# Two-layer trunk of differential attention, gated recurrence and mixture of experts

A Trainium2 kernel in raw Bass, and a series of changes to it. Each change is traced through the code, then its result is given.

The kernel runs two layers over 256 tokens of width 1024: differential attention in the first, a gated recurrence in the second, each followed by a shared expert and 64 routed experts taken two at a time. SP issues the weight loads into two `stream` slots and four expert slots, PE does the transposes and matmuls, and ACT and DVE empty PSUM and do the elementwise work. For each expert pair, PE gathers token rows, computes gate and up into bank 5, turns the hidden rows, computes the two `down` halves into banks 5 and 7, and scatters the results into accumulators in banks 0 to 3. Every order between engines comes from explicit semaphores whose counts grow through the run. Unrolled steps and `Fori` loops compute the awaited counts from the pair number.

## The inputs

The reference program's inputs, by name, type and shape:

~~~text
x: float32 [1, 256, 1024]
attn_w_in: float32 [1, 1024, 3072]
attn_w_out: float32 [1, 1024, 1024]
attn_lambda: float32 [1, 4, 64]
attn_subln: float32 [1, 128]
hgrn_w_in: float32 [1, 1024, 4096]
hgrn_w_out: float32 [1, 1024, 1024]
hgrn_lower_bounds: float32 [2, 1024]
hgrn_norm: float32 [1, 128]
moe_router: float32 [2, 1024, 64]
moe_router_bias: float32 [2, 64]
moe_w_gate_up: float32 [2, 64, 1024, 512]
moe_w_down: float32 [2, 64, 256, 1024]
shared_w_gate_up: float32 [2, 1024, 512]
shared_w_down: float32 [2, 256, 1024]
ln_gain: float32 [2, 2, 1024]
ln_bias: float32 [2, 2, 1024]
~~~

## The kernel

This version passes the check below. Parts that the changes do not touch are left out, as marked.

~~~python
import math
from contextlib import ExitStack
import numpy as np
import concourse.bass as bass
from concourse import mybir
ALU = mybir.AluOpType
ACT = mybir.ActivationFunctionType
AX = mybir.AxisListType.X
F32 = mybir.dt.float32
F32R = mybir.dt.float32r
I32 = mybir.dt.int32
P = 128
SEQ, D = 256, 1024
TT = SEQ // P
J = D // P
DEPTH = 2
CHUNK = 64
BANK = 512
HALVES = D // BANK
HEADS = 8
SUB = 64
ROT = SUB // 4
RH = ROT // 2
ROPE_THETA = 500000.0
NE, NG, TOPG, TOPK = 64, 8, 4, 8
GE = NE // NG
FF = D // 4
FT = FF // P
SLOTS = 64
PAIRS = NE // 2
RESIDUAL_AT = 8
SHARED_AT = 20
BLOCKS = SEQ // SLOTS
EXTRA = NE * (BLOCKS - 1)
OVF = SEQ * TOPK // SLOTS
ROUTED_SCALE = 2.5
ALPHA = (2 * DEPTH) ** 0.25
EPS = 1e-5
BIG = 3.0e38
FORGET_MIN = 1e-19
LEVELS = [128, 64, 32, 16, 8, 4, 2, 1]
NO_SLOT = 999.0
LAMBDA_INIT = 0.8 - 0.6 * math.exp(-0.3 * 0)
CONST_WIDTHS = dict(ident=P, before=P, ones=P, cos=TT * RH, sin=TT * RH, amask=P + SEQ,
# ... lines 45 to 49 left out
CONSTS = _at
COMPACT = [m for m in LEVELS if m < 32] + [0]
def constants():
    c = np.zeros((P, CONSTS), np.float32)
    def put(name, value):
        a, b = CONST_AT[name]
        c[:, a:b] = value
# ... lines 57 to 82 left out
ITEMS = []
# ... lines 84 to 89 left out
ITEM = {item: k for k, item in enumerate(ITEMS)}
ATTN_COLUMNS = [0, 1024, 2048, 512, 1536, 2560]
HGRN_COLUMNS = [2048, 1024, 1536, 0, 512, 2560, 3072, 3584]
TURN_BANK = [4, 5, 4, 5, 0, 1, 2, 3]
def unit_bank(n):
    return n % 4 if n < 4 or n >= 12 else 6 + n % 2
def level_bank(i):
    return [4, 6, 4, 5, 6, 7, 4, 5, 6][i]
def build_trunk(nc, x_in, attn_w_in, attn_w_out, attn_lambda, attn_subln, hgrn_w_in, hgrn_w_out,
# ... lines 99 to 101 left out
    def sb(name, shape, dt=F32):
        return ctx.enter_context(nc.sbuf_tensor(name, shape, dt))
    def sem(name):
        return ctx.enter_context(nc.semaphore(name))
    with ctx:
# ... lines 107 to 126 left out
        ps = ctx.enter_context(nc.psum_tensor("ps", [P, 8, BANK], F32))
        def const(name, width=None):
            a, b = CONST_AT[name]
            return cst[:, a:b]
        ident = const("ident")
        GU, DN = J * 2 * FF, FT * D
        def gate_up_of(slot):
            w = w_gu[:, slot, :] if slot < 2 else odd[:, (slot - 2) * GU:(slot - 1) * GU]
            return w
        def down_of(slot):
            return w_dn[:, slot, :] if slot < 2 else odd[:, 2 * GU + (slot - 2) * DN:2 * GU + (slot - 1) * DN]
        def part(tensor, at, *shape):
            v = tensor[:, at:at + int(np.prod(shape))]
            names = "abcd"[:len(shape)]
            return v.rearrange(f"p ({' '.join(names)}) -> p {' '.join(names)}", **dict(zip(names, shape))) if len(shape) > 1 else v
# ... lines 142 to 186 left out
        lb_rest = small[:, 162:170]
        lb_low = small[:, 170:178]
        c01 = part(small, 178, HEADS, 1)
        lb_sum = small[:, 186:194]
        lb_max = small[:, 194:202]
        norm_h = small[:, 202:203]
        lam_row = part(work, 4608, 4, SUB)
        lam_prod = part(work, 4864, 2, SUB)
        lb_raw = work[:, 5120:5120 + P]
        ln_in, ident_in, const_in, x_loaded, vec_in = sem("ln_in"), sem("ident_in"), sem("const_in"), sem("x_loaded"), sem("vec_in")
        router_in, bias_in = sem("router_in"), sem("bias_in")
        stream_in = [sem("stream_in0"), sem("stream_in1")]
        gu_in = [sem(f"gu_in{s}") for s in range(4)]
        dn_in = [sem(f"dn_in{s}") for s in range(4)]
        out_stored = sem("out_stored")
        x_ready, x_split = sem("x_ready"), sem("x_split")
        xT_ps, xT_act, xT_dve = sem("xT_ps"), sem("xT_act"), sem("xT_dve")
        proj_ps, proj_ev = sem("proj_ps"), sem("proj_ev")
        rope_ok, turn_ps, turn_act, turn_dve = sem("rope_ok"), sem("turn_ps"), sem("turn_act"), sem("turn_dve")
        sc_ps, nmax_ok, probs_ok, diff_ok = sem("sc_ps"), sem("nmax_ok"), sem("probs_ok"), sem("diff_ok")
        dT_ps, dT_ev, pv_ps, o_ev = sem("dT_ps"), sem("dT_ev"), sem("pv_ps"), sem("o_ev")
        lam_a, lam_b, lam_ok = sem("lam_a"), sem("lam_b"), sem("lam_ok")
        ms_ok, root_ok, on_ok = sem("ms_ok"), sem("root_ok"), sem("on_ok")
# ... lines 210 to 226 left out
        OV = [{n: sem(f"o{layer}_{n}") for n in ("gu_in", "dn_in", "pick", "xps", "xev", "gups", "silu", "hid", "tps", "tev", "dps", "yhi", "ylo", "done")}
              for layer in range(DEPTH)]
        block = ctx.enter_context(nc.Block())
        def rows(w):
            return w.rearrange("(p j) n -> p j n", j=J)
        def expert_gu(layer, e):
            w = moe_w_gate_up[layer]
            w = w[e] if isinstance(e, int) else w[bass.ds(e, 1)].rearrange("a d n -> (a d) n")
            return w.rearrange("(p j) n -> p (j n)", j=J)
        def expert_dn(layer, e):
            w = moe_w_down[layer]
            w = w[e] if isinstance(e, int) else w[bass.ds(e, 1)].rearrange("a d n -> (a d) n")
            return w.rearrange("(p j) n -> p (j n)", j=FT)
        def last_use(k):
            name, layer, c = ITEMS[k]
            return {"in": (proj_ps, 12 * layer + 2 * c + 2), "out": (outp_ps, 4 * layer + 2 * c + 2),
                    "ln": (x_ready, 4 * layer + 2 * c + 2), "sgu": (sh_ps, TT * (layer + 1)), "sdn": (sdn_ps, layer + 1)}[name]
        @block.sync
        def _(sp):
            def load_item(k):
                name, layer, c = ITEMS[k]
                if k >= 2:
                    sp.wait_ge(*last_use(k - 2))
                buf = stream[:, k % 2, :]
                if name == "in":
                    w, col = (attn_w_in, ATTN_COLUMNS[c]) if layer == 0 else (hgrn_w_in, HGRN_COLUMNS[c])
                    dst, src = buf.rearrange("p (j n) -> p j n", j=J), rows(w[0])[:, :, col:col + BANK]
                elif name == "out":
                    w = attn_w_out if layer == 0 else hgrn_w_out
                    dst = buf.rearrange("p (h n) -> p h n", h=HEADS)
                    src = w[0].rearrange("(h p) n -> p h n", p=P)[:, :, c * BANK:(c + 1) * BANK]
                elif name == "ln":
                    for i, v in enumerate((ln_gain, ln_bias)):
                        sp.dma_start(buf[:, i * D:(i + 1) * D], v[layer, c:c + 1, :].broadcast_to([P, D])).then_inc(stream_in[k % 2], 16)
                    return
                elif name == "sgu":
                    dst, src = buf, shared_w_gate_up[layer].rearrange("(p j) n -> p (j n)", j=J)
                else:
                    dst, src = buf[:, 0:DN], shared_w_down[layer].rearrange("(p j) n -> p (j n)", j=FT)
                sp.dma_start(dst, src).then_inc(stream_in[k % 2], 16)
            def load_pair(layer, p, e, u, parts=(0, 1), down_parts=(0, 1)):
                g = layer * PAIRS + p
                if not isinstance(g, int) or g >= 2:
                    sp.wait_ge(gu_ps, g - 1)
                for i in parts:
                    sp.dma_start(gate_up_of(2 * u + i), expert_gu(layer, e + i)).then_inc(gu_in[2 * u + i], 16)
                if not isinstance(g, int) or g >= 2:
                    sp.wait_ge(dn_ps, 2 * g - 2)
                for i in down_parts:
                    sp.dma_start(down_of(2 * u + i), expert_dn(layer, e + i)).then_inc(dn_in[2 * u + i], 16)
            sp.dma_start(cst[:, 0:P], consts[:, 0:P]).then_inc(ident_in, 16)
            for tt in range(TT):
                sp.dma_start(x[:, tt, :], x_in[0, tt * P:(tt + 1) * P, :]).then_inc(x_loaded, 16)
            load_item(0)
            sp.dma_start(cst[:, P:], consts[:, P:]).then_inc(const_in, 16)
            sp.dma_start(lam_row, attn_lambda.rearrange("a l s -> a (l s)").broadcast_to([P, 4 * SUB]).rearrange("p (l s) -> p l s", l=4)).then_inc(vec_in, 16)
            sp.dma_start(head_gain, attn_subln.rearrange("a n -> n a")).then_inc(vec_in, 16)
            sp.dma_start(norm_h, hgrn_norm.rearrange("a n -> n a")).then_inc(vec_in, 16)
            sp.dma_start(lb_raw[0:DEPTH * HEADS, :], hgrn_lower_bounds.rearrange("a (h p) -> (a h) p", p=P)).then_inc(vec_in, 16)
            load_item(1)
            for i, v in enumerate((ln_gain, ln_bias)):
                sp.dma_start(ln_first[:, i * D:(i + 1) * D], v[0, 0:1, :].broadcast_to([P, D])).then_inc(ln_in, 16)
            sp.dma_start(masks[:], level_masks).then_inc(const_in, 16)
            k = 2
            for layer in range(DEPTH):
                if layer == 1:
                    sp.wait_ge(moe_ps, layer)
                    sp.wait_ge(route_ok, layer)
                sp.dma_start(w_router[:], rows(moe_router[layer])).then_inc(router_in, 16)
                sp.dma_start(bias_row[:], moe_router_bias[layer:layer + 1, :].broadcast_to([P, NE])).then_inc(bias_in, 16)
                prefetch_at = ITEM["out", 0, 0] if layer == 0 else k
                while ITEMS[k] != ("ln", layer, 1):
                    if k == prefetch_at:
                        load_pair(layer, 0, 0, 0, down_parts=(0, 1)[:2 - layer])
                    load_item(k)
                    k += 1
                    if ITEMS[k] == ("out", 1, 1):
                        sp.wait_ge(lev_ps, 6)
                        load_pair(1, 0, 0, 0, parts=(), down_parts=(1,))
                    if ITEMS[k] == ("sdn", layer, 0):
                        sp.wait_ge(x_ready, 4 * layer + 2)
                        load_pair(layer, 1, 2, 1)
                        sp.dma_start(stream[:, k % 2, :], expert_gu(layer, 4)).then_inc(gu_in[0], 16)
                        load_pair(layer, 2, 4, 0, parts=(1,))
                        load_pair(layer, 3, 6, 1)
                        sp.wait_ge(gu_ps, layer * PAIRS + 3)
                with sp.Fori(2, PAIRS // 2) as it:
                    for u in range(2):
                        load_pair(layer, it * 2 + u, it * 4 + 2 * u, u)
                load_item(k)
                k += 1
                s = OV[layer]
                sp.wait_ge(ovf_ok, layer + 1)
                n = sp.value_load(ovf_list[0:1, 0:1], min_val=0, max_val=OVF - 1)
                with sp.If(n > 0):
                    sp.wait_ge(dn_ps, 2 * PAIRS * (layer + 1))
                    with sp.Fori(0, n) as i:
                        e = sp.value_load(ovf_list[0:1, bass.ds(i + 1, 1)], min_val=0, max_val=NE - 1)
                        sp.wait_ge(s["done"], i + 1)
                        sp.dma_start(gate_up_of(0), expert_gu(layer, e)).then_inc(s["gu_in"], 16)
                        sp.dma_start(down_of(0), expert_dn(layer, e)).then_inc(s["dn_in"], 16)
                with sp.Else():
                    sp.nop()
                if layer == 0:
# ... lines 331 to 336 left out
        @block.tensor
        def _(pe):
            def item(name, layer, c):
                k = ITEM[name, layer, c]
                n = sum(2 if ITEMS[i][0] == "ln" else 1 for i in range(k % 2, k + 1, 2))
                pe.wait_ge(stream_in[k % 2], 16 * n)
                return stream[:, k % 2, :]
            def turn_x(b, tt):
                if b == 0:
                    pe.wait_ge(x_loaded, 16 * TT)
                else:
                    pe.wait_ge(x_ready, 2 * (b - 1) + tt + 1)
                for j in range(J):
                    t = pe.transpose(ps[:, 2 * tt + j // 4, (j % 4) * P:(j % 4 + 1) * P],
                                     x[:, tt, j:D:J], ident)
                t.then_inc(xT_ps, 1)
            def xT_wait(b, tt):
                pe.wait_ge(xT_act, 2 * b + tt + 1)
                if b == 0 or tt == 1:
                    pe.wait_ge(xT_dve, b + tt + 1)
            def rows_unit(w, tt, n, js=range(J)):
                if n >= 4 and js[0] == 0:
                    pe.wait_ge(proj_ev, n - 3 if n >= 12 else max(n - 1, 4))
                for j in js:
                    t = pe.matmul(ps[:, unit_bank(n), :], xT[:, j, tt * P:(tt + 1) * P], w[:, j, :],
                                  start=(j == 0), stop=(j == J - 1))
                if js[-1] == J - 1:
                    t.then_inc(proj_ps, 1)
# ... lines 365 to 373 left out
            def turn_heads(o, tt, hh, bank):
                for i in range(4):
                    h = 4 * hh + i
                    t = pe.transpose(ps[:, bank, i * P:(i + 1) * P], o[:, tt, h * P:(h + 1) * P], ident)
                t.then_inc(oT_ps, 1)
            def out_unit(layer, c, tt, heads):
                w = item("out", layer, c).rearrange("p (h n) -> p h n", h=HEADS)
                for h in heads:
                    t = pe.matmul(ps[:, tt * HALVES + c, :], oT[:, h, tt * P:(tt + 1) * P], w[:, h, :],
                                  start=(h == 0), stop=(h == HEADS - 1))
                if heads[-1] == HEADS - 1:
                    t.then_inc(outp_ps, 1)
            pe.wait_ge(ident_in, 16)
            for tt in range(TT):
                turn_x(0, tt)
            for tt in range(TT):
                xT_wait(0, tt)
            def unit(n):
                rows_unit(item("in", 0, n // 2).rearrange("p (j n) -> p j n", j=J), n % 2, n)
            def turn(r):
                group, src = r // 4, (q_tok if r % 4 < 2 else k_tok)
                pe.wait_ge(rope_ok, r // 2 + 1)
                if r in (2, 3):
                    pe.wait_ge(turn_act if r == 2 else turn_dve, 1)
                if r == 4:
                    pe.wait_ge(probs_ok, 4)
                for i in range(2):
                    for tt in range(TT):
                        h = 4 * group + 2 * (r % 2) + i
                        t = pe.transpose(ps[:, TURN_BANK[r], (i * TT + tt) * P:(i * TT + tt + 1) * P],
                                         src[:, tt, h * P:(h + 1) * P], ident)
                t.then_inc(turn_ps, 1)
# ... lines 406 to 423 left out
            def turn_diff(h):
                pe.wait_ge(diff_ok, h + 1)
                if h:
                    pe.wait_ge(dT_ev, h)
                for i in range(3):
                    t = pe.transpose(ps[:, 4, i * P:(i + 1) * P], diff[:, h % 2, i * P:(i + 1) * P], ident)
                t.then_inc(dT_ps, 1)
            def values(h):
                pe.wait_ge(dT_ev, h + 1)
                pe.wait_ge(proj_ev, 6 if h < 4 else 12)
                if h >= 2:
                    pe.wait_ge(o_ev, h - 1)
                v, dT, a = v_tok[:, :, h * P:(h + 1) * P], diffT[:, h % 2, :], SEQ * (h % 2)
                pe.matmul(ps[:, 5, a:a + P], dT[:, 0:P], v[:, 0, :], start=True, stop=True)
                pe.matmul(ps[:, 5, a + P:a + SEQ], dT[:, P:2 * P], v[:, 0, :], start=True, stop=False)
                pe.matmul(ps[:, 5, a + P:a + SEQ], dT[:, 2 * P:3 * P], v[:, 1, :], start=False, stop=True)\
                  .then_inc(pv_ps, 1)
            unit(0)
            pe.wait_ge(vec_in, 64)
            pe.transpose(ps[:, 6, 0:DEPTH * HEADS], lb_raw[0:DEPTH * HEADS, :], ident[0:DEPTH * HEADS, 0:DEPTH * HEADS])\
              .then_inc(lb_ps, 1)
            for n in range(1, 4):
                unit(n)
            turn(0)
            turn(1)
            unit(4)
            turn(2)
            turn(3)
            scores(0)
            scores(1)
# ... lines 454 to 498 left out
            def gather(g, r, bank=4):
                if r == 0:
                    pe.wait_ge(pick_ok, g + 2)
                if bank == 4:
                    pe.wait_ge(xg_ev, 3 * g + r)
                for i in range(2):
                    j = 2 * r + i
                    for n, (tt, half) in enumerate([(tt, half) for tt in range(TT) for half in (x_hi, x_lo)]):
                        t = pe.matmul(ps[:, bank, i * 2 * P:(i + 1) * 2 * P].rearrange("p (u c) -> p u c", u=2),
                                      half[:, tt, j, :], pick[:, :, tt, :], start=(n == 0), stop=(n == 3))
                t.then_inc(xg_ps, 1)
            def turn_pick(g, u, gates, bank=4):
                if not isinstance(g, int) or g % PAIRS:
                    pe.wait_ge(xg_ev, 3 * g + (4, 2)[u])
                for tt in range(TT):
                    pe.transpose(ps[:, bank, tt * P:(tt + 1) * P], pick[:, u, tt, :].bitcast(F32), ident)
                for tt in range(TT):
                    t = pe.matmul(ps[:, bank, SEQ:SEQ + 2], pick[:, u, tt, :].bitcast(F32), gates(tt),
                                  start=(tt == 0), stop=(tt == TT - 1))
                t.then_inc(xg_ps, 1)
            def gate_up(g, u, turn, weights=gate_up_of, rounds=False):
                if not rounds:
                    pe.wait_ge(xg_ev, 3 * g + (4, 1)[u])
                for i in range(2):
                    pe.wait_ge(gu_in[2 * u + i], turn)
                for j in range(J):
                    if rounds and j % 2 == 0:
                        pe.wait_ge(xg_ev, 3 * g + j // 2 + 1)
                    for i in range(2):
                        a, b = i * SLOTS, (i + 1) * SLOTS
                        t = pe.matmul(ps[a:b, 5, :], xg[:, u, j, a:b],
                                      weights(2 * u + i)[:, j * BANK:(j + 1) * BANK],
                                      start=(j == 0), stop=(j == J - 1))
                t.then_inc(gu_ps, 1)
            def turn_hidden(g, u, layer, first):
                pe.wait_ge(hid_ok, g + 1)
                if first:
                    pe.wait_ge(shT_ev, TT * layer + 1)
                for f in range(FT):
                    t = pe.transpose(ps[:, 6, f * P:(f + 1) * P], hid[:, u, f:FF:FT], ident)
                t.then_inc(hidT_ps, 1)
            def down(g, u, half, turn):
                if half == 0:
                    pe.wait_ge(hidT_ev, g + 1)
                    for i in range(2):
                        pe.wait_ge(dn_in[2 * u + i], turn)
                for f in range(FT):
                    for i in range(2):
                        a, b = i * SLOTS, (i + 1) * SLOTS
                        at = f * D + half * BANK
                        t = pe.matmul(ps[a:b, 5 + 2 * half, :], hidT[:, u, f, a:b],
                                      down_of(2 * u + i)[:, at:at + BANK], start=(f == 0), stop=(f == FT - 1))
                t.then_inc(dn_ps, 1)
            def scatter(g, u, half, first=False, last=False):
                pe.wait_ge(ylo_ok, 2 * g + half + 1)
                if half == 0:
                    pe.wait_ge(xg_ev, 3 * g + (5, 3)[u])
                for tt in range(TT):
                    for y in (y_hi, y_lo):
                        pe.matmul(ps[:, tt * HALVES + half, :], place[:, u, tt * P:(tt + 1) * P], y[:, half, :],
                                  start=first and y is y_hi, stop=last and y is y_lo, skip_group_check=True)
            def experts(layer):
                pe.wait_ge(router_in, 16 * (layer + 1))
                for tt in range(TT):
                    turn_x(2 * layer + 1, tt)
                    xT_wait(2 * layer + 1, tt)
                    for j in range(J):
                        t = pe.matmul(ps[:, 4, tt * NE:(tt + 1) * NE], xT[:, j, tt * P:(tt + 1) * P], w_router[:, j, :],
                                      start=(j == 0), stop=(j == J - 1))
                t.then_inc(logit_ps, 1)
                def shared_gate_up(tt, js=range(J)):
                    w = item("sgu", layer, 0)
                    for j in js:
# ... lines 572 to 582 left out
                pe.matmul(count, ones, chosen[:, 0, :], start=True, stop=False)
                pe.matmul(count, ones, chosen[:, 1, :], start=False, stop=True).then_inc(pos_ps, 1)
                shared_gate_up(0, range(J - 2, J))
                pe.wait_ge(x_split, TT * (layer + 1))
                base = layer * PAIRS
                def turn_shared(tt):
                    pe.wait_ge(sh_hid, TT * layer + tt + 1)
                    if tt:
                        pe.wait_ge(hidT_ev, base + SHARED_AT)
                    for f in range(FT):
                        t = pe.transpose(ps[:, 6, BANK // 2 + f * P:BANK // 2 + (f + 1) * P], hid[:, 1, f:FF:FT], ident)
                    t.then_inc(shT_ps, 1)
                def turn_list():
                    pe.wait_ge(ovf_cols_ok, layer + 1)
                    for i in range(2):
                        a = P + NE + i * OVF
                        t = pe.matmul(ps[0:1, 0, a:a + OVF], ovf_cols[:, i:i + 1], ident[:, 0:OVF], start=True, stop=True)
                    t.then_inc(ovf_row_ps, 1)
# ... lines 601 to 610 left out
                def residual():
                    pe.wait_ge(alpha_ok, 2)
                    for tt in range(TT):
                        for half in range(HALVES):
                            for a in (alpha_hi, alpha_lo):
                                for part_ in (x_hi, x_lo):
                                    pe.matmul(ps[:, tt * HALVES + half, :].rearrange("t (p j) -> t p j", j=J), a[:],
                                              part_[:, tt, :, 64 * half:64 * (half + 1)].rearrange("t j p -> t p j"),
                                              start=False, stop=False, skip_group_check=True)
                def gates(e):
                    return lambda tt: gate[:, tt, e:e + 2] if isinstance(e, int) else gate[:, tt, bass.ds(e, 2)]
                def step(p, e, u, turn, last=False, first=False):
                    g = base + p
                    ahead = u == 1 and not last
                    if isinstance(p, int) and p == 2:
                        k = ITEM["sdn", layer, 0]
                        gate_up(g, u, turn, lambda n: gate_up_of(n) if n else stream[:, k % 2, :])
                    else:
                        gate_up(g, u, turn, rounds=first)
                    if first:
                        turn_pick(base, 0, gates(0))
                        turn_list()
                        turn_shared(0)
                    if ahead:
                        gather(g + 1, 0)
                    if not first:
                        scatter(g - 1, 1 - u, 1, first=isinstance(p, int) and p == 1)
                    turn_hidden(g, u, layer, first)
                    if ahead:
                        gather(g + 1, 1)
                    if u == 0:
                        turn_pick(g + 1, 1, gates(e + 2))
                    down(g, u, 0, turn)
                    if ahead:
                        gather(g + 1, 2)
                    down(g, u, 1, turn)
                    if ahead:
                        gather(g + 1, 3)
                    if first:
                        pe.wait_ge(ovf_ok, layer + 1)
                    scatter(g, u, 0, first=first, last=last)
                    if ahead:
                        turn_pick(g + 1, 0, gates(e + 2))
                def steps(a, b):
                    with pe.Fori(a, b) as it:
                        for u in range(2):
                            step(it * 2 + u, it * 4 + 2 * u, u, it * 16 + (first_turn + 16))
                first_turn = 16 * (PAIRS // 2) * layer
                for r in range(4):
                    gather(base, r, bank=(1, 2, 3, 7)[r])
                pe.wait_ge(sh_hid, TT * layer + 1)
                for p in range(4):
                    step(p, 2 * p, p % 2, first_turn + 16 * (p // 2 + 1), first=(p == 0))
                steps(2, RESIDUAL_AT // 2)
                residual()
# ... lines 666 to 675 left out
                with pe.If(n > 0):
                    pe.drain().then_inc(s["done"], 1)
                    with pe.Fori(0, n) as i:
# ... lines 679 to 695 left out
                        pe.wait_ge(s["xev"], i * 3 + 4)
                        pe.wait_ge(s["gu_in"], i * 16 + 16)
                        for j in range(J):
                            t = pe.matmul(ps[:, 5, :], xg[:, 0, j, :], gate_up_of(0)[:, j * BANK:(j + 1) * BANK],
# ... lines 700 to 705 left out
                        pe.wait_ge(s["tev"], i + 1)
                        pe.wait_ge(s["dn_in"], i * 16 + 16)
                        for half in range(HALVES):
                            for f in range(FT):
# ... lines 710 to 724 left out
            for tt in range(TT):
                turn_x(2, tt)
                xT_wait(2, tt)
                rows_unit(item("in", 1, 0).rearrange("p (j n) -> p j n", j=J), tt, 12 + tt)
            n = 14
# ... lines 730 to 734 left out
            def level(i):
                m = LEVELS[i] if i < len(LEVELS) else 0
                if m:
                    pe.wait_ge(lev_ok, i + 1)
                    A = h_A[i % 3]
# ... lines 740 to 765 left out
                t.then_inc(lev_ps, 1)
            def unit(n, js=range(J)):
                rows_unit(item("in", 1, (n - 12) // 2).rearrange("p (j n) -> p j n", j=J), n % 2, n, js)
            for i in range(9):
# ... lines 770 to 783 left out
            def turn_gated(hh, tt):
                pe.wait_ge(on_ok, 2 + 2 * hh + tt + 1)
                turn_heads(h_o, tt, hh, 4 + 2 * tt + hh)
# ... lines 787 to 803 left out
        def _(act):
            links = [0]
            def link(t):
                links[0] += 1
                t.then_inc(act_chain, 1)
                act.wait_ge(act_chain, links[0])
            def f(out_, in_, func=ACT.Copy, **kw):
                return nc.scalar.activation(out_, in_, func, **kw)
            def xT_copy(b, tt):
                act.wait_ge(xT_ps, 2 * b + tt + 1)
                n = 1 if b == 0 or tt == 1 else 2
                f(xT[:, 0:4 * n, tt * P:(tt + 1) * P].rearrange("p (a j) t -> p a j t", a=n),
                  ps[:, 2 * tt:2 * tt + n, :].rearrange("p a (j t) -> p a j t", j=4)).then_inc(xT_act, 1)
            def out_copy(n, tt, hh, bank, gain):
                act.wait_ge(oT_ps, n + 1)
                f(oT[:, 4 * hh:4 * hh + 4, tt * P:(tt + 1) * P], ps[:, bank, :].rearrange("p (h t) -> p h t", h=4),
                  scale=gain).then_inc(oT_ev, 1)
            def layer_norm(n):
                for tt in range(TT):
                    act.wait_ge(ln_var, 2 * n + tt + 1)
                    f(rstd[:, tt:tt + 1], eps_var[:, tt:tt + 1], ACT.Sqrt).then_inc(ln_std, 1)
                    if n < 3:
                        xT_copy(n + 1, tt)
            def split_x(n):
                for tt in range(TT):
                    act.wait_ge(x_ready, 2 * n + tt + 1)
                    f(x_hi[:, tt, :, :], x[:, tt, :].rearrange("t (p j) -> t j p", j=J)).then_inc(xhi_ok, 1)
# ... lines 831 to 836 left out
            def project(n):
                c, tt = n // 2, n % 2
                act.wait_ge(proj_ps, n + 1)
                f(qkv[:, c % 3, tt, (c // 3) * BANK:(c // 3 + 1) * BANK], ps[:, unit_bank(n), :]).then_inc(proj_ev, 1)
            def turned(r):
                act.wait_ge(turn_ps, r + 1)
                h = 4 * (r // 4)
                dst = a_qT if r % 4 < 2 else a_kT
                f(dst[:, h:h + 2, :], ps[:, TURN_BANK[r], :].rearrange("p (h t) -> p h t", h=2)).then_inc(turn_act, 1)
            def soften(h):
                act.wait_ge(nmax_ok, h + 1)
# ... lines 848 to 851 left out
                t.then_inc(probs_ok, 1)
            def weights(h):
                act.wait_ge(dT_ps, h + 1)
                f(diffT[:, h % 2, :], ps[:, 4, 0:P + SEQ]).then_inc(dT_ev, 1)
# ... lines 856 to 862 left out
            def root(hh):
                act.wait_ge(ms_ok, hh + 1)
                v = o_sq.rearrange("p (a h) -> p a h", a=TT)[:, :, 4 * hh:4 * hh + 4]
                r = o_rs.rearrange("p (a h) -> p a h", a=TT)[:, :, 4 * hh:4 * hh + 4]
                f(r, v, ACT.Sqrt).then_inc(root_ok, 1)
            act.wait_ge(const_in, 16)
            f(ident_r, ident).then_inc(mask_ok, 1)
            f(mask_r, const("amask")).then_inc(mask_ok, 1)
# ... lines 871 to 910 left out
            def experts(layer):
# ... lines 912 to 915 left out
                def shared_silu(tt):
                    act.wait_ge(sh_ps, TT * layer + tt + 1)
                    f(silu[:, 1, :], ps[:, 5, 0:FF], ACT.Silu).then_inc(sh_silu, 1)
                def shared_turned(tt):
                    act.wait_ge(shT_ps, TT * layer + tt + 1)
                    f(sh_hidT.rearrange("p (f a c) -> p f a c", f=FT, a=TT)[:, :, tt, :],
                      ps[:, 6, BANK // 2:BANK].rearrange("p (f c) -> p f c", f=FT)).then_inc(shT_ev, 1)
                def gathered(g, r, bank=4):
                    act.wait_ge(xg_ps, 3 * g + r + 1)
                    f(xg[:, :, 2 * r:2 * r + 2, :].rearrange("p u j c -> p j u c"),
                      ps[:, bank, :].rearrange("p (j u c) -> p j u c", j=2, u=2)).then_inc(xg_ev, 1)
                def placed(g, u, bank=4):
                    act.wait_ge(xg_ps, 3 * g + (5, 3)[u])
                    f(place[:, u, :], ps[:, bank, 0:SEQ])
                    f(gate_slot[0:SLOTS, u:u + 1], ps[0:SLOTS, bank, SEQ:SEQ + 1])
                    f(gate_slot[SLOTS:P, u:u + 1], ps[SLOTS:P, bank, SEQ + 1:SEQ + 2]).then_inc(xg_ev, 1)
                def step(p, u, last=False, first=False):
                    g = base + p
                    ahead = u == 1 and not last
                    act.wait_ge(gu_ps, g + 1)
                    f(silu[:, u, :], ps[:, 5, 0:FF], ACT.Silu).then_inc(silu_ok, 1)
                    if first:
                        placed(g, 0)
                        shared_turned(0)
                    if ahead:
                        gathered(g + 1, 0)
                    act.wait_ge(hidT_ps, g + 1)
                    f(hidT[:, u, :, :], ps[:, 6, 0:SEQ].rearrange("p (f c) -> p f c", f=FT)).then_inc(hidT_ev, 1)
                    if ahead:
                        gathered(g + 1, 1)
                    if u == 0:
                        placed(g + 1, 1)
                    for half in range(HALVES):
                        act.wait_ge(dn_ps, 2 * g + half + 1)
                        f(y_hi[:, half, :], ps[:, 5 + 2 * half, :]).then_inc(yhi_ok, 1)
                        if ahead:
                            gathered(g + 1, 2 + half)
                    if ahead:
                        placed(g + 1, 0)
                def steps(a, b):
                    with act.Fori(a, b) as it:
                        for u in range(2):
                            step(it * 2 + u, u)
                shared_silu(0)
                for r in range(4):
                    gathered(base, r, bank=(1, 2, 3, 7)[r])
                step(0, 0, first=True)
                step(1, 1)
                steps(1, SHARED_AT // 2)
                shared_silu(1)
                shared_turned(1)
                steps(SHARED_AT // 2, PAIRS // 2 - 1)
                step(PAIRS - 2, 0)
                step(PAIRS - 1, 1, last=True)
                s = OV[layer]
                act.wait_ge(ovf_ok, layer + 1)
                n = act.value_load(ovf_list[0:1, 0:1], min_val=0, max_val=OVF - 1)
                with act.If(n > 0):
                    act.wait_ge(s["done"], 1)
                    act.drain().then_inc(s["xev"], 1)
                    with act.Fori(0, n) as i:
                        for r in range(2):
                            act.wait_ge(s["xps"], i * 3 + (r + 1))
# ... lines 979 to 984 left out
                        act.wait_ge(s["tps"], i + 1)
                        f(hidT[:, 0, :, :], ps[:, 6, 0:SEQ].rearrange("p (f c) -> p f c", f=FT)).then_inc(s["tev"], 1)
                        act.wait_ge(s["dps"], i + 1)
                        for half in range(HALVES):
# ... lines 989 to 994 left out
            def project_rows(n):
                c, tt = (0 if n < 14 else 1 if n < 24 else (n - 24) // 2), n % 2
                act.wait_ge(proj_ps, n + 1)
                dst = (h_v if n < 24 else h_gate)[:, tt, c * BANK:(c + 1) * BANK]
                f(dst, ps[:, n % 4, :], ACT.Copy if n < 24 else ACT.Silu).then_inc(proj_ev, 1)
            project_rows(12)
            project_rows(13)
# ... lines 1002 to 1074 left out
        def _(dve):
            links = [0]
            def link(t):
                links[0] += 1
                t.then_inc(dve_chain, 1)
                dve.wait_ge(dve_chain, links[0])
# ... lines 1081 to 1083 left out
            def wait_item(name, layer, c):
                k = ITEM[name, layer, c]
                n = sum(2 if ITEMS[i][0] == "ln" else 1 for i in range(k % 2, k + 1, 2))
                dve.wait_ge(stream_in[k % 2], 16 * n)
                return stream[:, k % 2, :]
            def xT_copies(b):
                for tt in range(TT) if b == 0 else (1,):
                    dve.wait_ge(xT_ps, 2 * b + tt + 1)
                    nc.vector.tensor_copy(xT[:, 4:8, tt * P:(tt + 1) * P],
                                          ps[:, 2 * tt + 1, :].rearrange("p (j t) -> p j t", j=4)).then_inc(xT_dve, 1)
            def layer_norm(n, outp=None):
                if n == 0:
                    dve.wait_ge(ln_in, 32)
                    w = ln_first
                else:
                    w = wait_item("ln", n // 2, n % 2)
                def add(tt, half):
                    cols = slice(half * BANK, (half + 1) * BANK)
                    link(stt(out=x[:, tt, cols], in0=x[:, tt, cols], scalar=ALPHA, in1=ps[:, tt * HALVES + half, :],
                             op0=ALU.mult, op1=ALU.add))
                    return nc.vector.bn_stats(stats[:, tt, half, :], x[:, tt, cols])
                def variance(tt, t):
                    link(t)
                    link(nc.vector.bn_aggr(mean_var[:, tt, :], stats[:, tt, :, :].rearrange("p a b -> p (a b)")))
                    ts_op(eps_var[:, tt:tt + 1], mean_var[:, tt, 1:2], EPS, None, ALU.add).then_inc(ln_var, 1)
# ... lines 1109 to 1131 left out
            def split_x(layer):
                for tt in range(TT):
                    dve.wait_ge(xhi_ok, TT * layer + tt + 1)
                    tt_op(x_lo[:, tt, :, :], x[:, tt, :].rearrange("t (p j) -> t j p", j=J),
                          x_hi[:, tt, :, :].bitcast(F32), ALU.subtract).then_inc(x_split, 1)
            xT_copies(0)
            dve.wait_ge(vec_in, 64)
            dve.wait_ge(const_in, 32)
            ts_op(alpha_hi[:], ident, ALPHA, None, ALU.mult).then_inc(alpha_ok, 1)
            dve.wait_ge(alpha_ok, 1)
# ... lines 1142 to 1172 left out
            def turned(r):
                dve.wait_ge(turn_ps, r + 1)
                h = 4 * (r // 4) + 2
                dst = a_qT if r % 4 < 2 else a_kT
                nc.vector.tensor_copy(dst[:, h:h + 2, :],
                                      ps[:, TURN_BANK[r], :].rearrange("p (h t) -> p h t", h=2)).then_inc(turn_dve, 1)
            def front(h):
                u = h % 2
                dve.wait_ge(sc_ps, h + 1)
                nc.vector.tensor_reduce(row_max[:, u, 0:2], ps[:, 2 * u:2 * u + 2, 0:P], AX, ALU.max)
                link(nc.vector.tensor_reduce(row_max[:, u, 2:4], ps[:, 2 * u:2 * u + 2, P:P + SEQ], AX, ALU.max))
                ts_op(row_max[:, u, :], row_max[:, u, :], -SUB ** -0.5, None, ALU.mult).then_inc(nmax_ok, 1)
# ... lines 1185 to 1201 left out
            def of_heads(v, hh):
                return v.rearrange("p (a h) -> p a h", a=TT)[:, :, 4 * hh:4 * hh + 4]
            def mean_square(hh):
                dve.wait_ge(o_ev, 4 * hh + 4)
                ts_op(of_heads(o_sq, hh), of_heads(o_sq, hh), 1.0 / P, EPS, ALU.mult, ALU.add).then_inc(ms_ok, 1)
# ... lines 1207 to 1301 left out
            def read_list(layer):
                dve.wait_ge(ovf_row_ps, layer + 1)
                nc.vector.tensor_copy(ovf_list[:, 0:1], flags_sum[0:1, EXTRA - 1:EXTRA])
                nc.vector.tensor_copy(ovf_list[:, 1:1 + 2 * OVF], ps[0:1, 0, P + NE:P + NE + 2 * OVF]).then_inc(ovf_ok, 1)
            def shared(layer, tt):
                dve.wait_ge(sh_silu, TT * layer + tt + 1)
                tt_op(hid[:, 1, :], silu[:, 1, :], ps[:, 5, FF:2 * FF], ALU.mult).then_inc(sh_hid, 1)
            def experts(layer):
# ... lines 1310 to 1314 left out
                def one_hot(g, e, u):
                    if u == 0 and (not isinstance(g, int) or g):
                        dve.wait_ge(xg_ps, 3 * g)
                    s = slot[:, :, e:e + 2] if isinstance(e, int) else slot[:, :, bass.ds(e, 2)]
                    tt_op(pick[:, u, :, :].rearrange("p a (e c) -> p a e c", e=2), iota,
                          s[:, :, :, None].broadcast_to([P, TT, 2, SLOTS]), ALU.is_equal).then_inc(pick_ok, 1)
                def step(p, e, u, more=True):
                    g = base + p
                    if u == 1 and more:
                        one_hot(g + 1, e + 2, 0)
                        one_hot(g + 2, e + 4, 1)
                    dve.wait_ge(silu_ok, g + 1)
                    dve.wait_ge(xg_ev, 3 * g + (5, 3)[u])
                    stt(out=hid[:, u, :], in0=silu[:, u, :], scalar=gate_slot[:, u:u + 1], in1=ps[:, 5, FF:2 * FF],
                        op0=ALU.mult, op1=ALU.mult).then_inc(hid_ok, 1)
                    for half in range(HALVES):
                        dve.wait_ge(yhi_ok, 2 * g + half + 1)
                        tt_op(y_lo[:, half, :], ps[:, 5 + 2 * half, :], y_hi[:, half, :].bitcast(F32),
                              ALU.subtract).then_inc(ylo_ok, 1)
                one_hot(base, 0, 0)
                one_hot(base + 1, 2, 1)
                shared(layer, 0)
                list_overflow(layer)
                read_list(layer)
                def steps(a, b):
                    with dve.Fori(a, b) as it:
                        for u in range(2):
                            step(it * 2 + u, it * 4 + 2 * u, u)
# ... lines 1343 to 1455 left out
_INS = ["x", "attn_w_in", "attn_w_out", "attn_lambda", "attn_subln", "hgrn_w_in", "hgrn_w_out",
        "hgrn_lower_bounds", "hgrn_norm", "moe_router", "moe_router_bias", "moe_w_gate_up", "moe_w_down",
        "shared_w_gate_up", "shared_w_down", "ln_gain", "ln_bias"]
def kernel(**inputs):
# ... lines 1460 to 1465 left out
    args = [nc.dram_tensor(name, a.shape, mybir.dt.from_np(a.dtype), kind="ExternalInput").ap() for name, a in arrays.items()]
    out = nc.dram_tensor("out", (1, SEQ, D), F32, kind="ExternalOutput").ap()
# ... lines 1468 to 1470 left out
~~~

## The check

Each version is built for the chip and then run in the instruction-level simulator with its race detector on. The run must end, and the outputs must be finite and agree with the reference within bounds. A version can fail by a data race (a PSUM bank conflict among them), a semaphore race, a deadlock, NaN or inf, wrong values, a read of memory that it has not written, or a refusal by the build. The simulator fills memory that was never written with NaN and refuses most reads of bytes that still belong to an earlier tile.

## Change 1, to the kernel above

~~~diff
--- before.py
+++ after.py
@@ -193,10 +193,12 @@
         lam_row = part(work, 4608, 4, SUB)
         lam_prod = part(work, 4864, 2, SUB)
         lb_raw = work[:, 5120:5120 + P]
-        ln_in, ident_in, const_in, x_loaded, vec_in = sem("ln_in"), sem("ident_in"), sem("const_in"), sem("x_loaded"), sem("vec_in")
+        ln_in, ident_in, const_in, x_loaded, vec_in = sem("ln_in"), sem("ident_in"), sem("const_in"), [sem(f"x_loaded{tt}") for tt in range(TT)], sem("vec_in")
         router_in, bias_in = sem("router_in"), sem("bias_in")
         stream_in = [sem("stream_in0"), sem("stream_in1")]
         gu_in = [sem(f"gu_in{s}") for s in range(4)]
+        first_in = sem("first_in")
+        tail_gu_in, tail_dn_in = ([sem(f"tail_{n}_in{i}") for i in range(2)] for n in ("gu", "dn"))
         dn_in = [sem(f"dn_in{s}") for s in range(4)]
         out_stored = sem("out_stored")
         x_ready, x_split = sem("x_ready"), sem("x_split")
@@ -274,10 +276,26 @@
                     sp.wait_ge(dn_ps, 2 * g - 2)
                 for i in down_parts:
                     sp.dma_start(down_of(2 * u + i), expert_dn(layer, e + i)).then_inc(dn_in[2 * u + i], 16)
+            def load_last_pair(layer):
+                g, e = layer * PAIRS + PAIRS - 1, NE - 2
+                sp.wait_ge(gu_ps, g - 1)
+                for part_, arrived in enumerate((gu_in[2:4], tail_gu_in)):
+                    cols = slice(part_ * GU // 2, (part_ + 1) * GU // 2)
+                    for i in range(2):
+                        sp.dma_start(gate_up_of(2 + i)[:, cols], expert_gu(layer, e + i)[:, cols]).then_inc(arrived[i], 16)
+                sp.wait_ge(dn_ps, 2 * g - 2)
+                for half, arrived in enumerate((dn_in[2:4], tail_dn_in)):
+                    cols = slice(half * BANK, (half + 1) * BANK)
+                    for i in range(2):
+                        dst, src = (v.rearrange("p (f n) -> p f n", f=FT)[:, :, cols] for v in (down_of(2 + i), expert_dn(layer, e + i)))
+                        sp.dma_start(dst, src).then_inc(arrived[i], 16)
             sp.dma_start(cst[:, 0:P], consts[:, 0:P]).then_inc(ident_in, 16)
-            for tt in range(TT):
-                sp.dma_start(x[:, tt, :], x_in[0, tt * P:(tt + 1) * P, :]).then_inc(x_loaded, 16)
-            load_item(0)
+            first_dst, first_src = (v.rearrange("p (j n) -> p j n", j=J) if i == 0 else v for i, v in
+                                    enumerate((stream[:, 0, :], rows(attn_w_in[0])[:, :, 0:BANK])))
+            for tt in range(TT):
+                sp.dma_start(x[:, tt, :], x_in[0, tt * P:(tt + 1) * P, :]).then_inc(x_loaded[tt], 16)
+                js = slice(tt * J // 2, (tt + 1) * J // 2)
+                sp.dma_start(first_dst[:, js, :], first_src[:, js, :]).then_inc(first_in if tt == 0 else stream_in[0], 16)
             sp.dma_start(cst[:, P:], consts[:, P:]).then_inc(const_in, 16)
             sp.dma_start(lam_row, attn_lambda.rearrange("a l s -> a (l s)").broadcast_to([P, 4 * SUB]).rearrange("p (l s) -> p l s", l=4)).then_inc(vec_in, 16)
             sp.dma_start(head_gain, attn_subln.rearrange("a n -> n a")).then_inc(vec_in, 16)
@@ -310,9 +328,11 @@
                         load_pair(layer, 2, 4, 0, parts=(1,))
                         load_pair(layer, 3, 6, 1)
                         sp.wait_ge(gu_ps, layer * PAIRS + 3)
-                with sp.Fori(2, PAIRS // 2) as it:
+                with sp.Fori(2, PAIRS // 2 - 1) as it:
                     for u in range(2):
                         load_pair(layer, it * 2 + u, it * 4 + 2 * u, u)
+                load_pair(layer, PAIRS - 2, NE - 4, 0)
+                load_last_pair(layer)
                 load_item(k)
                 k += 1
                 s = OV[layer]
@@ -343,7 +363,7 @@
                 return stream[:, k % 2, :]
             def turn_x(b, tt):
                 if b == 0:
-                    pe.wait_ge(x_loaded, 16 * TT)
+                    pe.wait_ge(x_loaded[tt], 16)
                 else:
                     pe.wait_ge(x_ready, 2 * (b - 1) + tt + 1)
                 for j in range(J):
@@ -516,12 +536,15 @@
                     t = pe.matmul(ps[:, bank, SEQ:SEQ + 2], pick[:, u, tt, :].bitcast(F32), gates(tt),
                                   start=(tt == 0), stop=(tt == TT - 1))
                 t.then_inc(xg_ps, 1)
-            def gate_up(g, u, turn, weights=gate_up_of, rounds=False):
+            def gate_up(g, u, turn, weights=gate_up_of, rounds=False, last=False):
                 if not rounds:
                     pe.wait_ge(xg_ev, 3 * g + (4, 1)[u])
                 for i in range(2):
                     pe.wait_ge(gu_in[2 * u + i], turn)
                 for j in range(J):
+                    if last and j == J // 2:
+                        for i in range(2):
+                            pe.wait_ge(tail_gu_in[i], 16 * (g // PAIRS + 1))
                     if rounds and j % 2 == 0:
                         pe.wait_ge(xg_ev, 3 * g + j // 2 + 1)
                     for i in range(2):
@@ -537,11 +560,14 @@
                 for f in range(FT):
                     t = pe.transpose(ps[:, 6, f * P:(f + 1) * P], hid[:, u, f:FF:FT], ident)
                 t.then_inc(hidT_ps, 1)
-            def down(g, u, half, turn):
+            def down(g, u, half, turn, last=False):
                 if half == 0:
                     pe.wait_ge(hidT_ev, g + 1)
                     for i in range(2):
                         pe.wait_ge(dn_in[2 * u + i], turn)
+                elif last:
+                    for i in range(2):
+                        pe.wait_ge(tail_dn_in[i], 16 * (g // PAIRS + 1))
                 for f in range(FT):
                     for i in range(2):
                         a, b = i * SLOTS, (i + 1) * SLOTS
@@ -626,7 +652,7 @@
                         k = ITEM["sdn", layer, 0]
                         gate_up(g, u, turn, lambda n: gate_up_of(n) if n else stream[:, k % 2, :])
                     else:
-                        gate_up(g, u, turn, rounds=first)
+                        gate_up(g, u, turn, rounds=first, last=last)
                     if first:
                         turn_pick(base, 0, gates(0))
                         turn_list()
@@ -643,7 +669,7 @@
                     down(g, u, 0, turn)
                     if ahead:
                         gather(g + 1, 2)
-                    down(g, u, 1, turn)
+                    down(g, u, 1, turn, last)
                     if ahead:
                         gather(g + 1, 3)
                     if first:
~~~

The change loads `x` and the first weight item in separately signalled halves, and splits the last expert pair's weight loads between `gu_in`, `dn_in` and new tail semaphores. Two things are to be checked: whether `unit(0)` reads each half of `stream[:, 0, :]` only after that half has landed, and whether `gate_up` and `down` of the last pair wait for `tail_gu_in` and `tail_dn_in` before reading those columns.

`first_dst[:, js, :]` for `j` 0 to 3 signals `first_in`, and for `j` 4 to 7, later on SP's queue, signals `stream_in[0]`. `unit(0)` goes through `item("in", 0, 0)`, which waits for `stream_in[0]` at 16. Both copies have 128 partitions outermost on both sides, so each uses all 16 DMA engines. The Trainium skill, page "DMA: Bandwidth & Descriptors", states that an engine's semaphore increment lands only after every earlier write of that engine. Sixteen increments of the second copy therefore cover the first, and all eight `j` have landed.

`load_last_pair` pairs columns 0 to 2047 with `gu_in[2:4]` and 2048 to 4095 with `tail_gu_in`. Given `last`, `gate_up` awaits `tail_gu_in[i]` before `j` 4, whose column is 4 * 512 = 2048. The threshold `16 * (g // PAIRS + 1)` is 16 at `g` 31 and 32 at `g` 63, one increment of 16 per layer. `down` reads `f * D + half * BANK`; `dn_in[2:4]` covers `half` 0 for both `f`, and `elif last` awaits `tail_dn_in` for `half` 1. Each column range is read behind its own copy.

Verdict: it passes the check.

Result: the version passed the check.

## Change 2, on top of change 1

~~~diff
--- before.py
+++ after.py
@@ -404,10 +404,14 @@
                 if heads[-1] == HEADS - 1:
                     t.then_inc(outp_ps, 1)
             pe.wait_ge(ident_in, 16)
-            for tt in range(TT):
-                turn_x(0, tt)
-            for tt in range(TT):
-                xT_wait(0, tt)
+            turn_x(0, 0)
+            xT_wait(0, 0)
+            pe.wait_ge(first_in, 16)
+            first_w = stream[:, 0, :].rearrange("p (j n) -> p j n", j=J)
+            rows_unit(first_w, 0, 0, range(J // 2))
+            turn_x(0, 1)
+            rows_unit(item("in", 0, 0).rearrange("p (j n) -> p j n", j=J), 0, 0, range(J // 2, J))
+            xT_wait(0, 1)
             def unit(n):
                 rows_unit(item("in", 0, n // 2).rearrange("p (j n) -> p j n", j=J), n % 2, n)
             def turn(r):
@@ -458,7 +462,6 @@
                 pe.matmul(ps[:, 5, a + P:a + SEQ], dT[:, P:2 * P], v[:, 0, :], start=True, stop=False)
                 pe.matmul(ps[:, 5, a + P:a + SEQ], dT[:, 2 * P:3 * P], v[:, 1, :], start=False, stop=True)\
                   .then_inc(pv_ps, 1)
-            unit(0)
             pe.wait_ge(vec_in, 64)
             pe.transpose(ps[:, 6, 0:DEPTH * HEADS], lb_raw[0:DEPTH * HEADS, :], ident[0:DEPTH * HEADS, 0:DEPTH * HEADS])\
               .then_inc(lb_ps, 1)
@@ -565,9 +568,6 @@
                     pe.wait_ge(hidT_ev, g + 1)
                     for i in range(2):
                         pe.wait_ge(dn_in[2 * u + i], turn)
-                elif last:
-                    for i in range(2):
-                        pe.wait_ge(tail_dn_in[i], 16 * (g // PAIRS + 1))
                 for f in range(FT):
                     for i in range(2):
                         a, b = i * SLOTS, (i + 1) * SLOTS
~~~

The change starts the first projection unit on half of its weights before the second tile of `x` is transposed, and removes the `tail_dn_in` wait from `down`. Two things are to be checked: whether the unit's accumulation in bank 0 stays intact and ordered around `turn_x(0, 1)`, and whether `down` of the last pair at `half` 1 reads only columns whose DMA has landed.

`turn_x(0, 0)` writes banks 0 and 1, and `xT_wait(0, 0)` holds PE until ACT has copied bank 0 and DVE bank 1. `rows_unit(first_w, 0, 0, range(J // 2))` then opens bank 0 with `start` at `j` 0. `turn_x(0, 1)` writes `2 * tt + j // 4`, which is banks 2 and 3. The second `rows_unit` call continues bank 0 from `j` 4 without `start` and signals `proj_ps` once, at `j` 7. The sum in bank 0 is neither cleared nor disturbed, so this place holds.

`load_last_pair` issues four `down` copies: `half` 0 for slots 2 and 3, signalling `dn_in[2]` and `dn_in[3]`, then `half` 1, signalling `tail_dn_in[0]` and `tail_dn_in[1]`. At `half` 0, `down` waits for `dn_in[2 * u + i]`, which of these four counts only the first two. At `half` 1 it now goes straight to its matmuls. The first, with `f` 0 and `i` 0, reads columns 512 to 1023 of `down_of(2)`, which lie in `odd`. The copy signalling `tail_dn_in[0]` writes those columns, and the awaited counts concern only copies queued before it. PE can read `odd` while that copy is still writing: a data race.

Verdict: it fails with a data race.

Result: the version failed with a data race.

~~~text
RaceCondition: Single-core race (core 0)
READ(odd) without proper synchronization with prior op WRITE(odd) that updates tail_dn_in0 to 16, but this READ only waited on tail_dn_in0 >= 0. The prior op is SDMA packets on HWDGE queue of SP (qSPDynamicHW) engines 0,1,2,3,4,5,6,7,8,9,10,11,12,13,14,15 (#154 on engine 0).
Prior Instruction I-193 :  SP DMACopy out=[dt.float32@odd_set+8704:[[12288, 128], [1024, 2], [1, 512]]] in=[dt.float32@in_moe_w_down_set+16253440:[[1024, 256], [1, 1], [1, 512]]] queue=qSPDynamicHW mode=Copy oob_is_err=True cce_op=AluOpType.bypass single_packet=False ant_dge_precooked=False  update:S[tail_dn_in0]+=16
[cut]
~~~

## Change 3, on top of change 1

~~~diff
--- before.py
+++ after.py
@@ -404,10 +404,14 @@
                 if heads[-1] == HEADS - 1:
                     t.then_inc(outp_ps, 1)
             pe.wait_ge(ident_in, 16)
-            for tt in range(TT):
-                turn_x(0, tt)
-            for tt in range(TT):
-                xT_wait(0, tt)
+            turn_x(0, 0)
+            xT_wait(0, 0)
+            pe.wait_ge(first_in, 16)
+            first_w = stream[:, 0, :].rearrange("p (j n) -> p j n", j=J)
+            rows_unit(first_w, 0, 0, range(J // 2))
+            turn_x(0, 1)
+            rows_unit(item("in", 0, 0).rearrange("p (j n) -> p j n", j=J), 0, 0, range(J // 2, J))
+            xT_wait(0, 1)
             def unit(n):
                 rows_unit(item("in", 0, n // 2).rearrange("p (j n) -> p j n", j=J), n % 2, n)
             def turn(r):
@@ -458,7 +462,6 @@
                 pe.matmul(ps[:, 5, a + P:a + SEQ], dT[:, P:2 * P], v[:, 0, :], start=True, stop=False)
                 pe.matmul(ps[:, 5, a + P:a + SEQ], dT[:, 2 * P:3 * P], v[:, 1, :], start=False, stop=True)\
                   .then_inc(pv_ps, 1)
-            unit(0)
             pe.wait_ge(vec_in, 64)
             pe.transpose(ps[:, 6, 0:DEPTH * HEADS], lb_raw[0:DEPTH * HEADS, :], ident[0:DEPTH * HEADS, 0:DEPTH * HEADS])\
               .then_inc(lb_ps, 1)
@@ -659,8 +662,12 @@
                         turn_shared(0)
                     if ahead:
                         gather(g + 1, 0)
-                    if not first:
-                        scatter(g - 1, 1 - u, 1, first=isinstance(p, int) and p == 1)
+                    if isinstance(p, int) and p == 1:
+                        pe.wait_ge(ovf_ok, layer + 1)
+                        for half in range(HALVES):
+                            scatter(g - 1, 0, half, first=True)
+                    elif not first:
+                        scatter(g - 1, 1 - u, 1)
                     turn_hidden(g, u, layer, first)
                     if ahead:
                         gather(g + 1, 1)
@@ -672,9 +679,8 @@
                     down(g, u, 1, turn, last)
                     if ahead:
                         gather(g + 1, 3)
-                    if first:
-                        pe.wait_ge(ovf_ok, layer + 1)
-                    scatter(g, u, 0, first=first, last=last)
+                    if not first:
+                        scatter(g, u, 0, last=last)
                     if ahead:
                         turn_pick(g + 1, 0, gates(e + 2))
                 def steps(a, b):
~~~

The change starts the first projection unit earlier and moves pair 0's `half` 0 `scatter`, with the `ovf_ok` wait, into step 1 after its `gate_up`. Two things are to be checked: whether ACT and DVE have finished reading pair 0's `down` output in bank 5 before pair 1's `gate_up` writes it, and whether `first_in` and `stream_in[0]` cover the weight halves that `rows_unit` reads.

Pair 0's `down` writes bank 5 at `half` 0. ACT copies the bank to `y_hi` once `dn_ps` reaches 1, and DVE reads it again for `y_lo`, raising `ylo_ok`. In the version it starts from, step 0 ended with `scatter(g, u, 0, ...)`, whose `ylo_ok` wait held PE behind both reads. Now step 0 ends with `down(g, u, 1, turn, last)`, and step 1 opens with `gate_up`, which writes bank 5.

That `gate_up` waits for `xg_ev` at 3 * 1 + 1 = 4, a count pair 0's own `gate_up` already awaited, and for `gu_in[2]` and `gu_in[3]`. None of these counts ACT's copy, and the moved scatter's `ylo_ok` wait stands behind the writes. PE's write and ACT's read of bank 5 share partitions with no order between them. The Trainium skill, page "PSUM — Partial Sum Buffer", says the hardware does not arbitrate this and that a colliding read can return wrong data.

The weights hold: `j` 0 to 3 follow `first_in` at 16, and `item` awaits `stream_in[0]` at 16 before `j` 4 to 7. The failure is the collision in bank 5.

Verdict: it fails with a data race.

Result: the version failed with a data race.

~~~text
PsumBankConflict: PSUM bank conflict (core 0): Activation READ(ps) and the earlier PE WRITE(ps) both use PSUM bank 5, partitions 0-31, and nothing orders them: the earlier instruction is PE instruction #409 and engine Activation is only synchronized with PE instructions through #400. Two engines may not access one 2048-byte PSUM bank within the same 32-partition quadrant at the same time, reads included and whether or not their bytes overlap (here partitions 0-63 on PE and 0-127 on Activation): the bank is one single-ported RAM per partition and the hardware does not arbitrate. On trn2 the NEFF runs to completion and NRT reports TRAINIUM_NC_ERROR_TYPE_PSUM_COLLISION (NRT_EXEC_COMPLETED_WITH_ERR, code 1004), a colliding read can return corrupted data and a colliding Activation or DVE write is mostly dropped; measured for every pairing of a PE write, an Activation read or write and a DVE read or write in one block, clean across quadrants and across banks. Order the two with a semaphore wait, or put them on different banks. (neuron-cc's scheduler fences such pairs, in a pass concourse does not run; Tile serializes the accesses to each PSUM bank.)
[cut]
~~~

## Change 4, on top of change 1

~~~diff
--- before.py
+++ after.py
@@ -404,10 +404,14 @@
                 if heads[-1] == HEADS - 1:
                     t.then_inc(outp_ps, 1)
             pe.wait_ge(ident_in, 16)
-            for tt in range(TT):
-                turn_x(0, tt)
-            for tt in range(TT):
-                xT_wait(0, tt)
+            turn_x(0, 0)
+            xT_wait(0, 0)
+            pe.wait_ge(first_in, 16)
+            first_w = stream[:, 0, :].rearrange("p (j n) -> p j n", j=J)
+            rows_unit(first_w, 0, 0, range(J // 2))
+            turn_x(0, 1)
+            rows_unit(item("in", 0, 0).rearrange("p (j n) -> p j n", j=J), 0, 0, range(J // 2, J))
+            xT_wait(0, 1)
             def unit(n):
                 rows_unit(item("in", 0, n // 2).rearrange("p (j n) -> p j n", j=J), n % 2, n)
             def turn(r):
@@ -458,7 +462,6 @@
                 pe.matmul(ps[:, 5, a + P:a + SEQ], dT[:, P:2 * P], v[:, 0, :], start=True, stop=False)
                 pe.matmul(ps[:, 5, a + P:a + SEQ], dT[:, 2 * P:3 * P], v[:, 1, :], start=False, stop=True)\
                   .then_inc(pv_ps, 1)
-            unit(0)
             pe.wait_ge(vec_in, 64)
             pe.transpose(ps[:, 6, 0:DEPTH * HEADS], lb_raw[0:DEPTH * HEADS, :], ident[0:DEPTH * HEADS, 0:DEPTH * HEADS])\
               .then_inc(lb_ps, 1)
@@ -648,6 +651,8 @@
                 def step(p, e, u, turn, last=False, first=False):
                     g = base + p
                     ahead = u == 1 and not last
+                    if isinstance(p, int) and p == 1:
+                        pe.wait_ge(ylo_ok, 2 * g - 1)
                     if isinstance(p, int) and p == 2:
                         k = ITEM["sdn", layer, 0]
                         gate_up(g, u, turn, lambda n: gate_up_of(n) if n else stream[:, k % 2, :])
@@ -659,8 +664,12 @@
                         turn_shared(0)
                     if ahead:
                         gather(g + 1, 0)
-                    if not first:
-                        scatter(g - 1, 1 - u, 1, first=isinstance(p, int) and p == 1)
+                    if isinstance(p, int) and p == 1:
+                        pe.wait_ge(ovf_ok, layer + 1)
+                        for half in range(HALVES):
+                            scatter(g - 1, 0, half, first=True)
+                    elif not first:
+                        scatter(g - 1, 1 - u, 1)
                     turn_hidden(g, u, layer, first)
                     if ahead:
                         gather(g + 1, 1)
@@ -672,9 +681,8 @@
                     down(g, u, 1, turn, last)
                     if ahead:
                         gather(g + 1, 3)
-                    if first:
-                        pe.wait_ge(ovf_ok, layer + 1)
-                    scatter(g, u, 0, first=first, last=last)
+                    if not first:
+                        scatter(g, u, 0, last=last)
                     if ahead:
                         turn_pick(g + 1, 0, gates(e + 2))
                 def steps(a, b):
~~~

The change starts the first projection unit earlier, moves pair 0's `half` 0 `scatter` into step 1 beside the `half` 1 one, and adds a `ylo_ok` wait before that step's `gate_up`. Two things are to be checked: whether `ylo_ok` at `2 * g - 1` implies that ACT and DVE have both finished with bank 5, and whether `y_hi`, `y_lo` and `place[:, 0, :]` still hold pair 0's values at its scatters in step 1.

Each pair raises `ylo_ok` twice, so `2 * g - 1` is the count for `half` 0 of pair `g - 1`: 1 at `g` 1 and 65 at `g` 33. The DVE subtraction that raises it reads `ps[:, 5, :]` itself, and DVE first waits for the matching `yhi_ok`, which ACT raises when its copy out of bank 5 is complete. What both reads need of PE ends with `dn_ps`, already raised in step 0, so the wait closes no circle. Pair 1's `gate_up` finds bank 5 without a reader.

ACT rewrites `y_hi[:, half, :]` when `dn_ps` reaches `2 * g + half + 1`, a count raised by pair 1's `down`, behind both of pair 0's scatters in PE's stream. DVE rewrites `y_lo` after that copy. `place[:, 0, :]` is rewritten by `placed(g + 1, 0)`, which in layer 0 waits for `xg_ps` at 3 * 2 + 5 = 11. Step 0 leaves the count at 6, four gathers bring it to 10, and `turn_pick(g + 1, 0, gates(e + 2))` at the end of step 1 makes it 11. The Trainium skill, page "TensorE: Matmul & The Clock Gate", says matmuls complete in program order, so the scatters read pair 0's values.

Verdict: it passes the check.

Result: the version passed the check.

## Change 5, on top of change 4

~~~diff
--- before.py
+++ after.py
@@ -651,25 +651,19 @@
                 def step(p, e, u, turn, last=False, first=False):
                     g = base + p
                     ahead = u == 1 and not last
-                    if isinstance(p, int) and p == 1:
-                        pe.wait_ge(ylo_ok, 2 * g - 1)
                     if isinstance(p, int) and p == 2:
                         k = ITEM["sdn", layer, 0]
                         gate_up(g, u, turn, lambda n: gate_up_of(n) if n else stream[:, k % 2, :])
                     else:
-                        gate_up(g, u, turn, rounds=first, last=last)
+                        gate_up(g, u, turn, rounds=first)
                     if first:
                         turn_pick(base, 0, gates(0))
                         turn_list()
                         turn_shared(0)
                     if ahead:
                         gather(g + 1, 0)
-                    if isinstance(p, int) and p == 1:
-                        pe.wait_ge(ovf_ok, layer + 1)
-                        for half in range(HALVES):
-                            scatter(g - 1, 0, half, first=True)
-                    elif not first:
-                        scatter(g - 1, 1 - u, 1)
+                    if not first:
+                        scatter(g - 1, 1 - u, 1, first=isinstance(p, int) and p == 1)
                     turn_hidden(g, u, layer, first)
                     if ahead:
                         gather(g + 1, 1)
@@ -678,11 +672,12 @@
                     down(g, u, 0, turn)
                     if ahead:
                         gather(g + 1, 2)
-                    down(g, u, 1, turn, last)
+                    down(g, u, 1, turn)
                     if ahead:
                         gather(g + 1, 3)
-                    if not first:
-                        scatter(g, u, 0, last=last)
+                    if first:
+                        pe.wait_ge(ovf_ok, layer + 1)
+                    scatter(g, u, 0, first=first, last=last)
                     if ahead:
                         turn_pick(g + 1, 0, gates(e + 2))
                 def steps(a, b):
~~~

The change returns pair 0's `half` 0 `scatter` and the `ovf_ok` wait to their earlier positions, removes the added `ylo_ok` wait, and stops passing `last` to `gate_up` and `down`. Two things are to be checked: whether the last pair's matmuls read only weight columns whose DMAs have landed, and whether the `ylo_ok` wait inside `scatter` protects bank 5 from pair 1's `gate_up`.

`load_last_pair` splits each gate-up weight at `GU // 2` = 2048 columns. The lower halves of slots 2 and 3 signal `gu_in[2]` and `gu_in[3]`; the upper halves, queued after both, signal `tail_gu_in[0]` and `tail_gu_in[1]`. `gate_up(g, u, turn, rounds=first)` leaves `last` at its default `False`, so `if last and j == J // 2` skips the tail wait. The `gu_in` counts admit the loop at `j` 0 and cover `j` 0 to 3. At `j` 4 and `i` 0 the matmul reads from column 4 * 512 = 2048 of `gate_up_of(2)`, in `odd`, which the copy signalling `tail_gu_in[0]` may still be writing. That is a data race.

A second fault has the same form: `down(g, u, 1, turn)` skips the `tail_dn_in` wait for the `half` 1 columns. `step` issues `gate_up` before `down`, so the gate-up read is met first.

Bank 5 is in order. Step 0 again ends with `scatter(g, u, 0, ...)`, which waits for `ylo_ok` at `2 * g + 1`. DVE raises that count after ACT's `yhi_ok` and its own read of bank 5, ahead of pair 1's `gate_up`. The run still fails on `odd`.

Verdict: it fails with a data race.

Result: the version failed with a data race.

~~~text
RaceCondition: Single-core race (core 0)
READ(odd) without proper synchronization with prior op WRITE(odd) that updates tail_gu_in0 to 16, but this READ only waited on tail_gu_in0 >= 0. The prior op is SDMA packets on HWDGE queue of SP (qSPDynamicHW) engines 0,1,2,3,4,5,6,7,8,9,10,11,12,13,14,15 (#150 on engine 0).
Prior Instruction I-188 :  SP DMACopy out=[dt.float32@odd_set+2048:[[12288, 128], [1, 2048]]] in=[dt.float32@in_moe_w_gate_up_set+32507904:[[4096, 128], [1, 2048]]] queue=qSPDynamicHW mode=Copy oob_is_err=True cce_op=AluOpType.bypass single_packet=False ant_dge_precooked=True  update:S[tail_gu_in0]+=16
[cut]
~~~

## Change 6, on top of change 4

~~~diff
--- before.py
+++ after.py
@@ -651,8 +651,6 @@
                 def step(p, e, u, turn, last=False, first=False):
                     g = base + p
                     ahead = u == 1 and not last
-                    if isinstance(p, int) and p == 1:
-                        pe.wait_ge(ylo_ok, 2 * g - 1)
                     if isinstance(p, int) and p == 2:
                         k = ITEM["sdn", layer, 0]
                         gate_up(g, u, turn, lambda n: gate_up_of(n) if n else stream[:, k % 2, :])
@@ -664,12 +662,8 @@
                         turn_shared(0)
                     if ahead:
                         gather(g + 1, 0)
-                    if isinstance(p, int) and p == 1:
-                        pe.wait_ge(ovf_ok, layer + 1)
-                        for half in range(HALVES):
-                            scatter(g - 1, 0, half, first=True)
-                    elif not first:
-                        scatter(g - 1, 1 - u, 1)
+                    if not first:
+                        scatter(g - 1, 1 - u, 1, first=isinstance(p, int) and p == 1)
                     turn_hidden(g, u, layer, first)
                     if ahead:
                         gather(g + 1, 1)
@@ -681,8 +675,9 @@
                     down(g, u, 1, turn, last)
                     if ahead:
                         gather(g + 1, 3)
-                    if not first:
-                        scatter(g, u, 0, last=last)
+                    if first:
+                        pe.wait_ge(ovf_ok, layer + 1)
+                    scatter(g, u, 0, first=first, last=last)
                     if ahead:
                         turn_pick(g + 1, 0, gates(e + 2))
                 def steps(a, b):
~~~

The change returns pair 0's `half` 0 `scatter` and the `ovf_ok` wait to their earlier positions and removes the separate `ylo_ok` wait, still passing `last` to `gate_up` and `down`. Two things are to be checked: whether `scatter` of pair 0 at `half` 0 holds PE until bank 5 is drained before pair 1's `gate_up`, and whether each scatter bank's first write uses `start=True` after its earlier readers finish.

Step 0 ends with `scatter(g, u, 0, first=first, last=last)`, which opens with `pe.wait_ge(ylo_ok, 2 * g + half + 1)`: 1 in layer 0 and 65 in layer 1. DVE raises that count with the subtraction that reads bank 5, and issues it only after `yhi_ok` shows that ACT's copy of bank 5 is complete. The wait stands in PE's stream before step 1's `gate_up`, so both readers have left the bank before PE writes it. Later steps make the same wait for their own pair before the next `gate_up`.

A scatter writes banks `tt * HALVES + half`: 0 and 2 at `half` 0, 1 and 3 at `half` 1. `first=first` gives the former `start=True` in step 0, and `p == 1` gives it to the latter in step 1, on the `y_hi` matmul alone. Bank 0 holds the rows of `turn_list`, which DVE's `read_list` copies before raising `ovf_ok`, awaited just ahead. Banks 1, 2 and 3 hold gathers `r` 0 to 2, which ACT copies while raising `xg_ev`. Pair 0's `gate_up`, with `rounds`, awaited all four gather increments, these three among them. Every accumulator starts with its readers finished.

Verdict: it passes the check.

Result: the version passed the check.

## Change 7, to the kernel above

~~~diff
--- before.py
+++ after.py
@@ -929,14 +929,11 @@
                     f(place[:, u, :], ps[:, bank, 0:SEQ])
                     f(gate_slot[0:SLOTS, u:u + 1], ps[0:SLOTS, bank, SEQ:SEQ + 1])
                     f(gate_slot[SLOTS:P, u:u + 1], ps[SLOTS:P, bank, SEQ + 1:SEQ + 2]).then_inc(xg_ev, 1)
-                def step(p, u, last=False, first=False):
+                def step(p, u, last=False):
                     g = base + p
                     ahead = u == 1 and not last
                     act.wait_ge(gu_ps, g + 1)
                     f(silu[:, u, :], ps[:, 5, 0:FF], ACT.Silu).then_inc(silu_ok, 1)
-                    if first:
-                        placed(g, 0)
-                        shared_turned(0)
                     if ahead:
                         gathered(g + 1, 0)
                     act.wait_ge(hidT_ps, g + 1)
@@ -959,9 +956,9 @@
                 shared_silu(0)
                 for r in range(4):
                     gathered(base, r, bank=(1, 2, 3, 7)[r])
-                step(0, 0, first=True)
-                step(1, 1)
-                steps(1, SHARED_AT // 2)
+                placed(base, 0)
+                shared_turned(0)
+                steps(0, SHARED_AT // 2)
                 shared_silu(1)
                 shared_turned(1)
                 steps(SHARED_AT // 2, PAIRS // 2 - 1)
~~~

The change moves ACT's `placed(base, 0)` and `shared_turned(0)` ahead of pair 0's silu and runs steps 0 and 1 inside the `Fori` loop. Two things are to be checked: whether PE can reach the `xg_ps` and `shT_ps` increments that these calls need without waiting on pair 0's silu, and whether the loop from 0 issues the same waits and `xg_ev` order as the unrolled steps.

`placed(base, 0)` waits for `xg_ps` at `3 * base + 5`. PE raises four with its gathers, and `turn_pick(base, 0, gates(0))`, which skips its own wait because `g % PAIRS` is 0, raises the fifth. Before it, pair 0's `gate_up` awaits `gu_in` and the four `xg_ev` increments that ACT has already made with `gathered`. `shared_turned(0)` needs `shT_ps` from `turn_shared(0)`, behind waits on `ovf_cols_ok` and `sh_hid`. DVE runs `shared(layer, 0)`, `list_overflow(layer)` and `read_list(layer)` ahead of its `step`, and the `silu_ok` wait stands inside `step`. PE first needs pair 0's silu at `turn_hidden`, through `hid_ok`, after both increments.

`steps(0, SHARED_AT // 2)` starts with `it` 0, so `p` is 0 and 1 with `u` 0 and 1, and `ahead` is true only at `u` 1. Relative to `3 * base`, ACT raises `xg_ev` to 4 with the gathers, 5 with `placed(base, 0)`, 6 with `placed(g + 1, 1)`, 7 to 10 with the next gathers and 11 with `placed(g + 1, 0)`. The matching `xg_ps` waits are the same numbers, so order and counts equal those of the unrolled steps.

Verdict: it passes the check.

Result: the version passed the check.
